# A change to a kernel

A Trainium2 kernel in Tile. Each change is traced through the code before it is run; then its result is given, and at the end why.

## The inputs

From the reference program:

~~~python
D_MODEL = 2048
BATCH = 1
SEQ = 512
DEPTH = 2
CHUNK = 64
N_A_LAYERS = DEPTH // 2
N_B_LAYERS = DEPTH - N_A_LAYERS
EPS = 1e-6
A_INNER = 2 * D_MODEL
A_HEADS = 8
A_DV = A_INNER // A_HEADS
A_QK = A_INNER // 2
A_DK = A_QK // A_HEADS
CONV_W = 4
A_COLS = 2 * A_QK + 3 * A_INNER + 2 * A_HEADS
A_V0 = 2 * A_QK
A_O0 = A_V0 + A_INNER
A_Z0 = A_O0 + A_INNER
A_G0 = A_Z0 + A_INNER
B_HEADS = 16
B_DH = D_MODEL // B_HEADS
B_WIDTH = B_HEADS * B_DH
LEFT_CHUNKS = 8
BAND = (LEFT_CHUNKS + 1) * CHUNK
MAX_REL = 128
kernel_name = "yoco_mlstm_chunk_relpos_hybrid"
F32 = jnp.float32
_drawn_inputs = setup_inputs
def setup_inputs(seed: int = 0) -> dict:
    key = jax.random.key(seed)
    ks = jax.random.split(key, 24)
    def nrm(k, shape, fan):
        return jax.random.normal(k, shape, F32) * (fan ** -0.5)
    def small(k, shape, s):
        return jax.random.normal(k, shape, F32) * s
    x = jax.random.normal(ks[0], (BATCH, SEQ, D_MODEL), F32)
    c = jax.random.normal(ks[1], (BATCH, D_MODEL), F32)
    ada_w = 0.5 * nrm(ks[2], (DEPTH, D_MODEL, 3 * D_MODEL), D_MODEL)
    ada_b = small(ks[3], (DEPTH, 3 * D_MODEL), 0.02)
    g_pre = 1.0 + small(ks[4], (DEPTH, D_MODEL), 0.05)
    g_post = 1.0 + small(ks[5], (DEPTH, D_MODEL), 0.05)
    a_w_in = nrm(ks[6], (N_A_LAYERS, D_MODEL, A_COLS), D_MODEL)
    a_conv_w = nrm(ks[7], (N_A_LAYERS, CONV_W, 2 * A_QK), CONV_W)
    a_conv_b = small(ks[8], (N_A_LAYERS, 2 * A_QK), 0.02)
    i_bias = small(ks[9], (N_A_LAYERS, A_HEADS), 0.1)
    f_bias = jnp.linspace(3.0, 6.0, A_HEADS, dtype=F32)[None, :] + small(ks[10], (N_A_LAYERS, A_HEADS), 0.1)
    a_gate_b = jnp.concatenate([i_bias, f_bias], axis=-1)
    a_g_head = 1.0 + small(ks[11], (N_A_LAYERS, A_INNER), 0.05)
    a_w_out = nrm(ks[12], (N_A_LAYERS, A_INNER, D_MODEL), A_INNER)
    kv_ada_w = 0.5 * nrm(ks[13], (D_MODEL, 2 * D_MODEL), D_MODEL)
    kv_ada_b = small(ks[14], (2 * D_MODEL,), 0.02)
    kv_g = 1.0 + small(ks[15], (D_MODEL,), 0.05)
    kv_w = nrm(ks[16], (D_MODEL, 2 * B_WIDTH), D_MODEL)
    b_w_in = nrm(ks[17], (N_B_LAYERS, D_MODEL, 2 * B_WIDTH), D_MODEL)
    b_rel = small(ks[18], (N_B_LAYERS, B_HEADS, 2 * MAX_REL + 1), 0.5)
    b_w_out = nrm(ks[19], (N_B_LAYERS, B_WIDTH, D_MODEL), B_WIDTH)
    return {"x": x, "c": c, "ada_w": ada_w, "ada_b": ada_b, "g_pre": g_pre, "g_post": g_post,
            "a_w_in": a_w_in, "a_conv_w": a_conv_w, "a_conv_b": a_conv_b, "a_gate_b": a_gate_b,
            "a_g_head": a_g_head, "a_w_out": a_w_out, "kv_ada_w": kv_ada_w, "kv_ada_b": kv_ada_b,
            "kv_g": kv_g, "kv_w": kv_w, "b_w_in": b_w_in, "b_rel": b_rel, "b_w_out": b_w_out}
def setup_inputs(seed=0):
    import zlib
    import numpy as np
    out = dict(_drawn_inputs(seed))
    spreads = {}
    factors = {'a_conv_b': 8.0, 'a_g_head': 3.719, 'kv_ada_b': 3.282, 'kv_g': 5.639}
    for name, (base, spread) in spreads.items():
        noise = np.random.default_rng([zlib.crc32(name.encode()), seed]).standard_normal(out[name].shape)
        drawn = base * np.exp(spread * noise) if base else spread * noise
        out[name] = __import__('jax').numpy.asarray(drawn.astype(out[name].dtype))
    for name, factor in factors.items():
        out[name] = (out[name] * factor).astype(out[name].dtype)
    return out
~~~

## The kernel

This version passes the check below. Parts that the changes do not touch are left out, as marked.

~~~python
from contextlib import ExitStack
import numpy as np
import concourse.bass as bass
import concourse.tile as tile
from concourse import mybir
from concourse._compat import with_exitstack
F32 = mybir.dt.float32
F32R = mybir.dt.float32r
AF = mybir.ActivationFunctionType
ALU = mybir.AluOpType
AX = mybir.AxisListType
P = 128
D = 2048
S = 512
KT = D // P
NH = 8
DK = 256
DV = 512
INNER = 4096
V0 = 4096
O0 = V0 + INNER
Z0 = O0 + INNER
G0 = Z0 + INNER
BH = 16
EPS = 1e-6
NEG = -1.0e30
REL = 257
EXTW = 640
AHEAD = 300
# ... lines 30 to 36 stand in the diff
ATT_PAIRS = 8
UNITS = KT // 2
def unit_order(f):
    return [*range(f, f + 1), 0, *range(f + 1, UNITS), *range(1, f)] if f < UNITS else [*range(UNITS)]
def first_steps():
    out = [("lead", k, 0) for k in range(*BLOCKS[0])]
    for b, (k0, k1) in enumerate(BLOCKS):
        lead = list(range(*BLOCKS[b + 1])) if b + 1 < len(BLOCKS) else []
        later = [(h, ka) for h in range(1, FIRST) for ka in range(k0, k1, 2)]
        done = 0
# ... lines 47 to 52 left out
def stream():
# ... lines 54 to 68 left out
    for b, k, h in first_steps():
        add("a_w_in", [k] if b == "lead" else [k, k + 1], V0 + h * DV)
    for h in range(FIRST, NH):
        tile_b("a_w_in", V0 + h * DV)
    for h in range(NH):
        for c in (h * DK, V0 // 2 + h * DK):
# ... lines 75 to 77 left out
    for k0 in (0, KT):
        for pair, g in out_steps(k0):
            tile_b("a_w_out", g * 512, k0, k0 + KT)
    for _ in PAIRS:
        for g in range(2):
            tile_b("kv_w", D + g * 512)
    for i in range(UNITS):
        tile_s("kv_w", 2 * i * P, (2 * i + 1) * P, KEY_PAIRS[i])
    for g in range(2, 4):
        tile_b("kv_w", D + g * 512)
    for h in range(BH):
        tile_s("b_w_in", h * P, D + h * P, ATT_PAIRS)
    for g in range(3):
        tile_b("b_w_out", g * 512)
    for _ in PAIRS:
# ... lines 93 to 99 left out
KVB = CB + 96
GPRE = KVB + 32
GPOST = GPRE + 32
# ... lines 103 to 109 left out
def hybrid_trunk(ctx, tc, xT, xN, c, adaT, cols, wst, wg, ext, kc, out):
    nc = tc.nc
    order = stream()
    const = ctx.enter_context(tc.tile_pool(name="const", bufs=1))
    dram = ctx.enter_context(tc.tile_pool(name="scr", bufs=1, space=bass.MemoryType.DRAM))
    xp = ctx.enter_context(tc.tile_pool(name="xp", bufs=KT))
    psP = ctx.enter_context(tc.tile_pool(name="psP", bufs=5, space=bass.MemoryType.PSUM))
    psA = ctx.enter_context(tc.tile_pool(name="psA", bufs=3, space=bass.MemoryType.PSUM))
    def pool(name, bufs=1, **kw):
        return tc.tile_pool(name=name, bufs=bufs, reuse_waits="tile", **kw)
    wp = ctx.enter_context(tc.tile_pool(name="wp", bufs=3))
    ysc = dram.tile([NH, P, 4, S], F32, name="ysc")
    vrow = [dram.tile([4, P, S], F32, name=f"vrow{h}") for h in range(NH)]
    scd = dram.tile([D], F32, name="scd")
    gsc = dram.tile([2, NH, S], F32, name="gsc")
    xsc = dram.tile([4, P, D], F32, name="xsc")
# ... lines 126 to 137 left out
    ssq = const.tile([P, 16], F32, name="ssq")
    rsn = const.tile([P, 4], F32, name="rsn")
    ssum = const.tile([P, S], F32, name="ssum")
# ... lines 141 to 144 left out
    ident = kcs[:, 0:128]
# ... lines 146 to 158 left out
    def rawtile(name):
        return wp.tile([P, 1024], F32, tag="raw", name=name, bufs=3)
    def load():
        i, at, _ = wpos
        mat, units = order[i]
        n = sum(w for blocks, _ in units for _, _, w in blocks)
        raw = rawtile(f"wr{i}")[:, :n]
        nc.sync.dma_start(raw, wst[at : at + P * n].rearrange("(p n) -> p n", p=P))
        group.update(raw=raw, n=n, sums=None)
        sevens = [u for u, (_, seven) in enumerate(units) if seven]
        if sevens:
            t = wsp[0].tile([P, 1024], F32, tag="ws", name=f"ws{i}", bufs=2)
            us = slice(sevens[0], sevens[-1] + 1)
            r, t4 = (v.rearrange("p (u a b) -> p u a b", u=2, a=4)[:, us] for v in (raw, t))
# ... lines 173 to 181 left out
    def stage():
        i, at, u = wpos
# ... lines 184 to 187 left out
        with tc.high_priority(ahead[0]):
# ... lines 189 to 193 left out
            split(hi[:, :m], lo[:, :m], group["raw"][:, c0 : c0 + m])
# ... lines 195 to 198 left out
    def wpiece(want):
# ... lines 200 to 202 left out
        assert mat == want
        early = t is not None or AHEAD_ALL
        if early and wpos[0] < len(order):
            stage()
        staged.pop(0)
        if t is not None:
# ... lines 209 to 211 left out
    def mm(ps, a, b, start, stop):
        nc.tensor.matmul(ps, a, b, start=start, stop=stop)
    def mm3(ps, ah, al, bh, bl, start, stop):
        mm(ps, ah, bh, start, False)
        mm(ps, ah, bl, False, False)
        mm(ps, al, bh, False, stop)
    def proj_v(mat, k, n, pss, first, last):
        hi, lo = wpiece(mat)
        for m, ps in enumerate(pss):
            t = slice(m * P, (m + 1) * P)
            for j in range(n):
                w = slice(j * 512, (j + 1) * 512)
                mm3(ps, h1[k + j][:, 0, t], h1[k + j][:, 1, t], hi[:, w], lo[:, w], k + j == first, k + j == last)
    def proj_b(mat, xs, pss, ms=range(4), kts=KT, at={}, late=0):
        held = []
        for k0 in range(0, kts, 2):
# ... lines 228 to 230 left out
            if k0 >= kts - 2 * late and k0 < kts - 2:
                continue
            for group in [[pm] for pm in zip(pss, ms)] if k0 == kts - 2 else [list(zip(pss, ms))]:
                for ka, hi, lo in held:
                    for j in range(2):
                        k = ka + j
                        x = xs(k) if callable(xs) else xs[k]
                        w = slice(j * 512, (j + 1) * 512)
                        for ps, m in group:
                            t = slice(m * P, (m + 1) * P)
                            mm3(ps, x[:, 0, t], x[:, 1, t], hi[:, w], lo[:, w], k == 0, k == kts - 1)
            held.clear()
    def proj_s(mat, xs, ss, f, z1, z2, name, at={}):
        h0, h1_ = slice(0, 256), slice(256, 512)
        D, C, A, B = [newp(f"ps_{n}{name}") for n in "dcab"]
        begun = set()
        def acc(hi, lo, ps, cols, b, x, last=False):
            start = id(ps) not in begun
            begun.add(id(ps))
            w = slice(b * P, (b + 1) * P)
            mm3(ps[:, cols], hi[:, w], lo[:, w], x[:, 0, :], x[:, 1, :], start, last)
        def plain(k, hi, lo, halves=(0, 1)):
            for t in halves:
                for j in range(2):
                    acc(hi, lo, (A, B)[t], slice(0, S), 2 * j + t, xs[2 * k + j])
        def seven(k):
            s, x0, x1 = ss[k], xs[2 * k], xs[2 * k + 1]
            d = [(D, h0, 0, x0[:, :, h0]), (D, h1_, 5, s[1])]
# ... lines 259 to 275 left out
        for i in range(first, UNITS):
# ... lines 277 to 286 left out
            for step in steps:
                acc(*w, *step, end and (step[0] is B or step[1] is h1_))
        with tc.high_priority(AHEAD):
            nc.scalar.copy(z1[:, 0, :], D[:, h0])
            nc.vector.tensor_tensor(z2[:, 1, :], z1[:, 0, :], D[:, h1_], op=ALU.subtract)
# ... lines 292 to 299 left out
    def half_sums(raw, pl, tag, name, bufs):
        a11, a12, a21, a22 = (raw[:, i // 2, i % 2, :] for i in range(4))
# ... lines 302 to 306 left out
        for h in range(2):
            s = pl.tile([P, 2, S], F32R, tag=tag, name=f"{name}_{h}", bufs=bufs)
            split(s[:, 0, :], s[:, 1, :], raw[:, h].rearrange("p a t -> p (a t)"))
            out.append(s)
        return out[1][:, :, :256], out[1][:, :, 256:], out[0][:, :, :256], out[0][:, :, 256:]
    def three_sums(raw, pl, name, bufs):
        a11, a12, a21, a22 = (raw[:, i // 2, i % 2, :] for i in range(4))
# ... lines 314 to 319 left out
        split(s[:, 0, :].rearrange("p (a t) -> p a t", a=2), s[:, 1, :].rearrange("p (a t) -> p a t", a=2), raw[:, :, 1, :])
# ... lines 321 to 323 left out
    def newa(name):
        return psA.tile([P, S], F32, tag="a", name=name)
    def modulated(x, rstd, a, shift, hi, lo, tmp):
        nc.vector.scalar_tensor_tensor(tmp, x, a, rstd, op0=ALU.mult, op1=ALU.mult)
        nc.scalar.activation(hi, tmp, AF.Identity, bias=shift)
        nc.vector.scalar_tensor_tensor(lo, tmp, shift, hi.bitcast(F32), op0=ALU.add, op1=ALU.subtract)
    phA = ExitStack()
    tp = phA.enter_context(pool("t1", bufs=4, side="right"))
    mst = ExitStack()
    ap_ = mst.enter_context(pool("ada", side="right"))
    scB = ap_.tile([P, D], F32, name="scB")
    vst = ExitStack()
    vp = vst.enter_context(pool("va"))
    st = ExitStack()
    sp = st.enter_context(pool("start"))
# ... lines 339 to 341 left out
    def ada_load(i, j, p, n, pin=lambda ins: ins):
        at = p.tile([P, D // 2], F32, tag="ada", name=f"ada{i}_{j}", bufs=n)
        pin(nc.sync.dma_start(at, adaT[i, :, j * D // 2 : (j + 1) * D // 2]))
        return i, j, at
    def ada_sum(i, j, at, pin=lambda ins: ins):
        pin(nc.vector.tensor_tensor_reduce(
            at, at, scB[:, j * D // 2 : (j + 1) * D // 2], 1.0, mod[:, i : i + 1] if j else col(CB + i),
            ALU.mult, ALU.add, mod[:, i : i + 1]
        ))
    def amul_col(slot, scale_i, g_i):
        nc.vector.scalar_tensor_tensor(
            amul[:, slot : slot + 1], mod[:, scale_i : scale_i + 1], one_c, col(g_i), op0=ALU.add, op1=ALU.mult
# ... lines 354 to 356 left out
    pin = tc.keep_in_program_order
    crow = [tp.tile([P, S], F32, tag="t", name=f"crow{i}")[0:1] for i in range(4)]
# ... lines 359 to 361 left out
    rstd0 = ssum
# ... lines 363 to 372 left out
    for i in range(4):
        ps = newp(f"ps_c{i}")
        mm(ps, ones_f[0:1, :], crow[i], True, True)
        nc.scalar.activation(scB[:, i * S : (i + 1) * S], ps, AF.Silu)
    nc.sync.dma_start(scd.unsqueeze(0), scB[0:1, :])
    pss = newa("ps_x")
    def token_sums(x, first, last):
        for m in range(4):
            mm(pss[:, m : m + 1], x[:, m * P : (m + 1) * P], ones_f[:, 0:1], first and m == 0, last and m == 3)
    for q in range(4):
        pair = []
        for i in range(2):
# ... lines 385 to 387 left out
            pair.append(sq[:, 0, :])
        if q < 3:
            pin(nc.vector.tensor_tensor(pair[0], pair[0], pair[1], op=ALU.add))
            token_sums(pair[0], q == 0, False)
        else:
            token_sums(pair[0], False, False)
            token_sums(pair[1], False, True)
    rc = sp.tile([P, 4], F32, name="rc")
    nc.scalar.activation(rc, pss[:, 0:4], AF.Sqrt, bias=eps_c, scale=1.0 / D)
# ... lines 397 to 399 left out
    psr = newa("ps_rb")
    for m in range(4):
        dg = tp.tile([P, S], F32, tag="t", name=f"dg{m}")[:, :P]
        pin(nc.vector.tensor_scalar(dg, ident, rc[:, m : m + 1], None, op0=ALU.mult))
        mm(psr[:, m * P : (m + 1) * P], ones_f, dg, m == 0, m == 3)
# ... lines 405 to 409 left out
    va = [[vp.tile([P, S], F32, name=f"va{h}_{m}") for m in range(4)] for h in range(1, FIRST)]
    def rows_input(k):
# ... lines 412 to 414 left out
        amul_col(k, KT + k, GPRE + k)
        ht = xp.tile([P, 2, S], F32R, tag="x", name=f"h1_{k}")
        tmp = tp.tile([P, S], F32, tag="t", name=f"h1t_{k}")
        modulated(xt[k], rstd0 if k else psr, amul[:, k : k + 1], mod[:, k : k + 1], ht[:, 0, :], ht[:, 1, :], tmp)
        h1.append(ht)
    def keep_rows(h, m, ps):
        v = tp.tile([P, S], F32, tag="t", name=f"vk{h}_{m}")
        nc.scalar.copy(v, ps)
        nc.sync.dma_start(vrow[h][m], v)
    for b, k, h in first_steps():
# ... lines 425 to 429 left out
        if k == k0:
            ps = [newp(f"ps_l{h}_{k}")] + [newa(f"ps_l{h}_{k}_{m}") for m in range(1, 4)]
# ... lines 432 to 447 left out
    wsp.append(ctx.enter_context(tc.tile_pool(name="wsp", bufs=2, reuse_waits="tile")))
    hq = phA.enter_context(pool("hq"))
    bp = mst.enter_context(pool("ada1", side="right"))
    gst = ExitStack()
    hp = gst.enter_context(pool("gates", side="right"))
    graw = tp.tile([P, KT, 16], F32, tag="t", name="graw")
# ... lines 454 to 456 left out
    def gates():
        g_ps = newa("ps_g")
        for k in range(KT):
            for i in range(2):
                mm(g_ps[:32], gw[:, k, :], h1[k][:, i, :], k == 0 and i == 0, k == KT - 1 and i == 1)
        g32 = tp.tile([P, S], F32, tag="t", name="g32")
        nc.scalar.copy(g32[:32], g_ps[:32])
        ps_i, ps_f = newa("ps_li"), newa("ps_f")
        mm(ps_i[:8], sel[:, 0:8], g32[:32], True, True)
        mm(ps_f[:8], sel[:, 8:16], g32[:32], True, True)
        f, u, w = (hp.tile([P, S], F32, name=f"gate_{t}")[:8] for t in "fuw")
        e = ssum[:8]
        gbi, gbf = cl[:8, GB : GB + 1], cl[:8, GB + 1 : GB + 2]
        nc.scalar.activation(f, ps_f[:8], AF.Identity, bias=gbf)
# ... lines 471 to 475 left out
        nc.vector.tensor_tensor(e, e, w, op=ALU.mult)
        nc.scalar.activation(u, u, AF.Ln)
        nc.vector.tensor_tensor(u, u, e, op=ALU.subtract)
        nc.vector.scalar_tensor_tensor(f, f, 0.0, u, op0=ALU.min, op1=ALU.subtract)
        on = tp.tile([P, S], F32, tag="t", name="gate_one")[:8]
        nc.vector.memset(on, 1.0)
        nc.vector.tensor_tensor_scan(u, on, f, 0.0, ALU.mult, ALU.add)
        nc.vector.scalar_tensor_tensor(e, ps_i[:8], gbi, u, op0=ALU.add, op1=ALU.subtract)
        nc.vector.tensor_tensor_scan(w, e, e, 0.0, ALU.max, ALU.max)
        nc.vector.tensor_scalar(on, w, -1.0, None, op0=ALU.mult)
        nc.sync.dma_start(gsc[0], on)
# ... lines 487 to 495 stand in the diff
        nc.scalar.activation(acc, ps, AF.Identity, bias=col(CBIAS + ch), scale=col(CW + 96 + ch))
        for d in range(1, 4):
            nc.vector.scalar_tensor_tensor(
                acc[:, d:], ps[:, : S - d], col(CW + 32 * (3 - d) + ch), acc[:, d:], op0=ALU.mult, op1=ALU.add
            )
        nc.scalar.activation(acc, acc, AF.Silu)
        t = hp.tile([P, 2, S], F32R, tag="qk", name=f"qk_{name}", bufs=4)
        split(t[:, 0, :], t[:, 1, :], acc)
        return t
    def sums(ps, x, name):
        t = hp.tile([P, 2, S], F32R, tag="qk", name=f"sp_{name}", bufs=4)
        split(t[:, 0, :], t[:, 1, :], x)
        mm(ps, ones_r, t[:, 0, :], True, False)
        mm(ps, ones_r, t[:, 1, :], False, True)
    half_cols = [2 * KT + i for i in range(KT)] + [96 + i for i in range(32)][:HALF_KV]
    pending = [(i, j) for i in half_cols for j in range(2)]
    loaded = []
    def background(n):
        for a in loaded:
            ada_sum(*a, tc.keep_in_program_order)
        loaded.clear()
        for b, (i, j) in enumerate(pending[:n]):
# ... lines 518 to 542 stand in the diff
    def gates_out(layer, a=0, b=KT):
        gg = ggate[:, layer * KT + a : layer * KT + b]
        c0 = 48 * layer + 2 * KT
        g0 = GPOST + layer * KT
        nc.vector.tensor_tensor(gg, mod[:, c0 + a : c0 + b], cl[:, g0 + a : g0 + b], op=ALU.mult)
        ps = newa(f"ps_gg{layer}_{a}")
        nc.tensor.transpose(ps[: b - a, :P], gg, ident)
        row = tp.tile([P, S], F32, tag="t", name=f"gg{layer}_{a}")[: b - a, :P]
        nc.scalar.copy(row, ps[: b - a, :P])
        nc.sync.dma_start(ggd[layer, a:b], row)
    h1s = []
    def head_sums():
# ... lines 555 to 561 left out
        a, b = slice(0, 256), slice(256, 512)
# ... lines 563 to 568 left out
    def head_splits():
# ... lines 570 to 574 left out
        a, b = slice(0, 256), slice(256, 512)
# ... lines 576 to 580 left out
    def pair(c, name, at={}):
        z1, z2 = (acp.tile([P, 2, 256], F32, tag="so", name=f"{name}_{i}", bufs=6) for i in range(2))
        proj_s("a_w_in", h1, h1s, HEAD_PAIRS, z1, z2, name, at)
        return [z.rearrange("p a t -> p (a t)") for z in (z1, z2)]
    def scores(h, j, qk, pr, nm, nmd, tot):
        n = S - P * j
        t0 = min(P * j, 256)
        ps = newa(f"ps_s{h}_{j}")
        for kk in range(2):
            q, k = qk[kk], qk[2 + kk]
            s = slice(j * P, (j + 1) * P)
            mm3(ps[:, : S - t0], k[:, 0, s], k[:, 1, s], q[:, 0, t0:], q[:, 1, t0:], kk == 0, kk == 1)
        psn = ps[:, P * j - t0 : S - t0]
        e = tp.tile([P, S], F32, tag="t", name=f"e{h}_{j}")
        a = aT[:, j, h : h + 1]
        nc.scalar.activation(e[:, 0:P], nmd[:, j, :], AF.Exp, bias=a)
        if n > P:
            nc.scalar.activation(e[:, P:n], nm[:, P * (j + 1) :], AF.Exp, bias=a)
        if j < 3:
            nc.vector.scalar_tensor_tensor(e[:, :n], psn, DK**-0.5, e[:, :n], op0=ALU.mult, op1=ALU.mult)
            t = hp.tile([P, 2, n], F32R, tag=f"p{j}", name=f"p{h}_{j}")
            split(t[:, 0, :], t[:, 1, :], e[:, :n])
        else:
            t = hp.tile([P, n], F32, tag=f"p{j}", name=f"p{h}_{j}")
            nc.vector.scalar_tensor_tensor(t, psn, DK**-0.5, e[:, :n], op0=ALU.mult, op1=ALU.mult)
        pr.append(t)
        if j == 0:
            tot.append(e)
        else:
            nc.vector.tensor_tensor(
                tot[0][:, P * j :], tot[0][:, P * j :], e[:, :n] if j < 3 else t, op=ALU.add
            )
    for h in range(FIRST, NH):
# ... lines 614 to 619 stand in the diff
        proj_b("a_w_in", lambda k: h1[k], pv, at=at)
# ... lines 621 to 627 stand in the diff
                background(3)
            gates_out(0)
            mst.close()
            hrst = ExitStack()
            hr = hrst.enter_context(pool("hr", bufs=4, side="right"))
    head_splits()
    head_sums()
    head_splits()
    assert len(h1s) == HEAD_PAIRS
    hrst.close()
    hst = ExitStack()
    acp = hst.enter_context(pool("acc"))
    hp = hst.enter_context(pool("head"))
    ones_r = hp.tile([P, P], F32R, name="ones_r")
# ... lines 642 to 654 stand in the diff
        nmd = hp.tile([P, 4, P], F32, tag="nmd", name=f"nmd{h}")
        nc.sync.dma_start(nm, gsc[0, h].partition_broadcast(P))
        nc.sync.dma_start(em, gsc[1, h].partition_broadcast(P))
        nc.gpsimd.tensor_tensor(
            nmd, nm.rearrange("p (a b) -> p a b", a=4), maskd.unsqueeze(1).to_broadcast([P, 4, P]), op=ALU.add
        )
        pr, tot, v = [], [], []
        def rows_back(m):
            if m == 3:
                t = hp.tile([P, S], F32, tag="v3", name=f"v{h}_{m}")
                nc.sync.dma_start(t, vrow[h][m])
            else:
                raw = tp.tile([P, S], F32, tag="t", name=f"vr{h}_{m}")
                nc.sync.dma_start(raw, vrow[h][m])
                t = hp.tile([P, 2, S], F32R, tag="qk", name=f"v{h}_{m}", bufs=4)
                split(t[:, 0, :], t[:, 1, :], raw)
            v.append(t)
        score = [lambda j=j: scores(h, j, qk, pr, nm, nmd, tot) for j in range(4)]
        fetch = [lambda m=m: rows_back(m) for m in range(4)]
# ... lines 674 to 679 stand in the diff
            nc.vector.tensor_tensor(o, o, sz, op=ALU.mult)
            so.append(o)
        tot = tot[0]
        den = newa(f"ps_d{h}")
        sums(den, tot, f"d{h}")
        dd = tp.tile([P, S], F32, tag="t", name=f"dd{h}")
        nc.scalar.activation(dd, den, AF.Abs)
        nc.vector.tensor_tensor(dd, dd, em, op=ALU.max)
        nc.scalar.activation(dd, dd, AF.Square, scale=EPS**0.5)
        sqs = hp.tile([P, S], F32, tag="nmd", name=f"sqs{h}")
        for i in range(4):
            d = slice(i * P, (i + 1) * P)
            ps = newa(f"ps_n{h}_{i}")
            for j in range(3):
                mm3(ps[:, P * j :], v[j][:, 0, d], v[j][:, 1, d], pr[j][:, 0, :], pr[j][:, 1, :], j == 0, False)
            mm(ps[:, 384:], v[3][:, d], pr[3], False, True)
            if i == 0:
                nc.scalar.activation(sqs, ps, AF.Square)
            else:
                sq = tp.tile([P, S], F32, tag="t", name=f"sq{h}_{i}")
                nc.scalar.activation(sq, ps, AF.Square)
                nc.vector.tensor_tensor(sqs, sqs, sq, op=ALU.add)
            nc.vector.scalar_tensor_tensor(so[i], ps, col(GHEAD + 4 * h + i), so[i], op0=ALU.mult, op1=ALU.mult)
        ps = newa(f"ps_q{h}")
        sums(ps, sqs, f"q{h}")
        nc.vector.scalar_tensor_tensor(dd, ps, 1.0 / DV, dd, op0=ALU.mult, op1=ALU.add)
        nc.vector.tensor_scalar(dd, dd, 1e-34, 1e35, op0=ALU.max, op1=ALU.min)
        nc.scalar.activation(dd, dd, AF.Sqrt)
        nc.vector.reciprocal(dd, dd)
        for i in range(4):
            nc.vector.tensor_tensor(so[i], so[i], dd, op=ALU.mult)
            nc.sync.dma_start(ysc[h, :, i, :], so[i])
    def amul_cols(a, m, g):
# ... lines 713 to 718 stand in the diff
    scp = tst.enter_context(pool("sch", side="right"))
    tp = tst.enter_context(pool("t2", bufs=3, side="right"))
    nst = ExitStack()
    np_ = nst.enter_context(pool("turn", bufs=6, side="right"))
    rst = [ExitStack(), ExitStack()]
    rp = [rst[i].enter_context(pool(f"rp{i}", side="right")) for i in (1, 0)][::-1]
    yst = ExitStack()
    yp = yst.enter_context(pool("yin", bufs=3))
    ys = []
    def y_tile(k):
        while len(ys) <= k:
# ... lines 730 to 743 stand in the diff
    def evac(ps, m, g, dst):
        nc.vector.tensor_tensor(dst, ps, gb, op=ALU.mult)
        nc.scalar.activation(newa(f"sqy{m}_{g}"), ps, AF.Square, accum_out=ssq[:, 4 * m + g : 4 * m + g + 1])
    def row_rstd(m):
        r = rsn[:, m : m + 1]
        nc.vector.reduce_sum(r, ssq[:, 4 * m : 4 * m + 4], axis=AX.X)
# ... lines 750 to 763 stand in the diff
        row_rstd(m)
    def key_input(k, tmp, t):
        w = t.stop - t.start
        nc.scalar.activation(tmp, tmp, AF.Identity, bias=mod[:, 96 + k : 97 + k], scale=amul[:, KT + k : KT + k + 1])
        if len(hkv) <= k:
            hkv.append(xp.tile([P, 2, S], F32R, tag="x", name=f"hkv{k}"))
        split(hkv[k][:, 0, t], hkv[k][:, 1, t], tmp)
    def turned(pair, gs, use):
        ms = PAIRS[pair]
        t = slice(2 * P * pair, 2 * P * (pair + 1))
        for g in gs:
            xn = []
            for i, m in enumerate(ms):
                n = np_.tile([P, S], F32, tag="n", name=f"xn{m}_{g}")
                nc.vector.tensor_scalar(n, yt[m][g], rsn[:, m : m + 1], None, op0=ALU.mult)
                xn.append(n)
            for kk in range(2):
                k = 4 * g + 2 * kk
                ps = newa(f"ps_x{pair}_{k}")
                for j in range(2):
                    for i in range(2):
                        c0 = (2 * j + i) * P
                        nc.tensor.transpose(
                            ps[:, c0 : c0 + P], xn[i][:, (2 * kk + j) * P : (2 * kk + j + 1) * P], ident
                        )
                keep = np_.tile([P, 2, 2 * P], F32, tag="n", name=f"xk{pair}_{k}")
                nc.scalar.copy(keep.rearrange("p a t -> p (a t)"), ps)
                nc.sync.dma_start(nsc[pair][k // 2].rearrange("p (a t) -> p a t", a=2), keep)
                if use:
                    for j in range(2):
                        key_input(k + j, ps[:, j * 2 * P : (j + 1) * 2 * P], t)
    def kept(k):
        tmp = tp.tile([P, 2, 2, 2 * P], F32, tag="f", name=f"xt{k}", bufs=2)
        for pair in range(2):
            nc.sync.dma_start(tmp[:, pair], nsc[pair][k].rearrange("p (a t) -> p a t", a=2))
        return tmp
    hkv = []
    yr = [rp[m // 2].tile([P, D], F32, name=f"y{m}") for m in range(4)]
    yt = [[yr[m][:, g * S : (g + 1) * S] for g in range(4)] for m in range(4)]
    def rows(k0, g, ms, at):
        ps = [newp(f"ps_y{k0}_{g}_{m}") for m in ms]
        proj_b("a_w_out", lambda k: y_tile(k0 + k), ps, ms=ms, at=at)
        with tc.high_priority(AHEAD):
            for p, m in zip(ps, ms):
                if k0 == 0:
                    nc.scalar.copy(yt[m][g], p)
                else:
                    y = yt[m][g]
                    nc.vector.tensor_tensor(y, y, p, op=ALU.add)
                    nc.scalar.activation(newa(f"sqy{m}_{g}"), y, AF.Square, accum_out=ssq[:, 4 * m + g : 4 * m + g + 1])
                    nc.vector.tensor_tensor(y, y, gb, op=ALU.mult)
    step = [0]
    def first_half():
        step[0] += 1
        y_half()
        if step[0] % 2:
            y_half()
    def keyed(k):
        for kk in (k // 2, k // 2 + 1):
            tmp = tp.tile([P, S], F32, tag="t", name=f"xp{kk}")
            nc.gpsimd.dma_start(tmp, nsc[0][kk])
            for i in range(2):
                key_input(2 * kk + i, tmp[:, 2 * P * i : 2 * P * (i + 1)], slice(0, 2 * P))
    for g in range(4):
        rows(0, g, range(4), {k: first_half for k in range(0, KT, 2)})
    for pair, g in out_steps(KT):
        gate_row(0, g)
# ... lines 831 to 848 stand in the diff
        for i, (p, m) in enumerate(zip(pv, ms)):
            if g < 2:
                v = tp.tile([P, S], F32, tag="t", name=f"v{g}_{m}")
            else:
                if i % 2 == 0:
                    z = zp.tile([P, 2, S], F32, tag="z", name=f"v{g}_{m}")
                v = z[:, i % 2, :]
            nc.scalar.copy(v, p)
            nc.sync.dma_start(vsc[g][m], v)
# ... lines 858 to 862 left out
    def input_sums(n=1):
        for _ in range(n):
            late = len(hs) == KT // 2
            k = len(h2s) if late else len(hs)
# ... lines 867 to 871 left out
            raw = fetched.pop(0)
            for i in range(2):
                c = 2 * k + i
                r = raw[:, :, i, :]
                shift, a = (48 + c, 2 * KT + c) if late else (96 + c, KT + c)
                nc.scalar.activation(r, r, AF.Identity, bias=mod[:, shift : shift + 1], scale=amul[:, a : a + 1])
            if late:
                h2s.append(three_sums(raw, kq, f"h2s{k}", ATT_PAIRS))
            else:
                hs.append(half_sums(raw, kp, "k", f"hs{k}", KT))
    residual(2)
# ... lines 883 to 889 stand in the diff
        if pair == 0:
            rst[1].close()
            nst.close()
            kst = ExitStack()
            kp = kst.enter_context(pool("kp", bufs=KT))
# ... lines 895 to 913 stand in the diff
        n = -(-ATT_PAIRS // 2)
        ks = [k for k in range((g - 2) * n, min((g - 1) * n, ATT_PAIRS))]
        values(g, range(4), {2 + 4 * i: input_sums for i, k in enumerate(ks)})
    h2 = []
    for k in range(0, KT, 2):
        raw = kept(k // 2)
        for i in range(2):
            c = k + i
            h2.append(xp.tile([P, 2, S], F32R, tag="x", name=f"h2_{c}"))
            r = raw[:, :, i, :]
            nc.vector.tensor_scalar(
                r, r, amul[:, 2 * KT + c : 2 * KT + c + 1], mod[:, 48 + c : 49 + c], op0=ALU.mult, op1=ALU.add
            )
        if k // 2 < ATT_PAIRS:
            nc.vector.tensor_tensor(raw[:, 1, 0, :], raw[:, 1, 0, :], raw[:, 1, 1, :], op=ALU.subtract)
            h2s[k // 2][0] = h2[k][:, :, 256:]
        for i in range(2):
            hi, lo = (h2[k + i][:, j, :].rearrange("p (a t) -> p a t", a=2) for j in range(2))
            split(hi, lo, raw[:, :, i, :])
    zst.close()
    tst.close()
    tail = ExitStack()
    at = tail.enter_context(pool("att", side="right"))
    kv = []
    def fetch(h):
        t = at.tile([P, 2, S], F32, tag="kv", name=f"kv{h}", bufs=3)
        nc.sync.dma_start(t[:, 0, :], ksc[h // 2][:, h % 2, :])
        d = slice((h % 4) * P, (h % 4 + 1) * P)
        nc.sync.dma_start(t[:, 1, :].rearrange("p (a t) -> p a t", a=4), vsc[h // 4][:, :, d].rearrange("m p t -> p m t"))
        kv.append(t)
    fetch(0)
    def queries(h, mid):
# ... lines 946 to 952 left out
        split(q[:, 0, :], q[:, 1, :], qz[:, P:S])
        sz = qz[:, S:]
        nc.scalar.activation(sz, sz, AF.Silu)
        k = at.tile([P, 2, S], F32R, tag="kk", name=f"k{h}")
        split(k[:, 0, :], k[:, 1, :], kv[h][:, 0, :])
        bias = at.tile([P, S], F32, tag="b", name=f"bias{h}")
        b0 = bsc[h]
        nc.sync.dma_start(bias, bass.AP(b0.tensor, b0.offset + P - 1, [[EXTW - 1, P], [1, S]]))
        nc.vector.memset(bias[:64, 448:512], NEG)
# ... lines 962 to 991 stand in the diff
            else:
                t = at.tile([P, n], F32, tag=f"pt{j}", name=f"pt{h}_{j}")
                nc.scalar.copy(t, ps[:, :n])
            pts.append(t)
        v = at.tile([P, 2, 384], F32R, tag="vv", name=f"vv{h}")
        split(v[:, 0, :], v[:, 1, :], kv[h][:, 1, :384])
        return pts, v
    def mixed(h, pts, v, sz):
        ps = newa(f"ps_o{h}")
        for j in range(3):
            d = slice(P * j, P * (j + 1))
            mm3(ps[:, P * j :], v[:, 0, d], v[:, 1, d], pts[j][:, 0, :], pts[j][:, 1, :], j == 0, False)
        mm(ps[:, 384:], kv[h][:, 1, 384:], pts[3], False, True)
        nc.vector.tensor_tensor(sz, ps, sz, op=ALU.mult)
        nc.sync.dma_start(y2c[h // 2][:, h % 2, :], sz)
    qs, ptv, szs = {}, {}, {}
    def attend(h, pr):
        if h > 1:
            mixed(h - 2, *ptv.pop(h - 2), szs.pop(h - 2))
        if 0 < h <= BH:
            pr.extend(weights(h - 1, *qs.pop(h - 1)))
    for h in range(BH):
        pr = []
        qs[h], szs[h] = queries(h, lambda: attend(h, pr))
        if h:
            ptv[h - 1] = flipped(h - 1, pr)
    ast.close()
    ost = ExitStack()
    op = [ost.enter_context(pool("op0", bufs=8))]
    tp = ost.enter_context(pool("t3", bufs=2))
    gp = ost.enter_context(pool("gate"))
    scB = gp.tile([P, D], F32, name="scG")
    nc.sync.dma_start(scB, scd.partition_broadcast(P))
    yo = [[] for _ in range(4)]
    x2 = []
    def last_rows():
        tail.close()
        op.append(ost.enter_context(pool("op1", bufs=8)))
        rp = ost.enter_context(pool("x2", bufs=8))
# ... lines 1031 to 1035 left out
    pr = []
    def turn_last():
        ptv[BH - 1] = flipped(BH - 1, pr)
    ending = {2: lambda: attend(BH, pr), 6: turn_last, 8: lambda: attend(BH + 1, None)}
    y2 = []
    def y2_tile(k):
        while len(y2) <= k:
            i = len(y2)
            raw = wsp[0].tile([P, 2, S], F32, tag="ws", name=f"y2r{i}", bufs=2)
            nc.sync.dma_start(raw, y2c[i // 2])
            for j in range(2):
                t = xp.tile([P, 2, S], F32R, tag="x", name=f"y2_{i + j}")
                split(t[:, 0, :], t[:, 1, :], raw[:, j, :])
                y2.append(t)
        return y2[k]
    def finish(m):
        rs = row_rstd(m)
        for g in range(4):
            y = yo[m][g]
            nc.vector.scalar_tensor_tensor(y, y, rs, x2[m][g], op0=ALU.mult, op1=ALU.add)
            nc.sync.dma_start(out[m, :, g * S : (g + 1) * S], y)
    left = {g: [(80 + 4 * g + i, j) for i in range(4) for j in range(2)] for g in range(4)}
    held = []
    def last_gates(g, n):
        for i, j, at in held:
            nc.vector.tensor_tensor_reduce(
                at, at, scB[:, j * D // 2 : (j + 1) * D // 2], 1.0, mod[:, i : i + 1] if j else col(CB + i),
                ALU.mult, ALU.add, mod[:, i : i + 1]
            )
        held.clear()
# ... lines 1066 to 1087 stand in the diff
            with tc.high_priority(AHEAD):
                for p, m in zip(ps, pair):
                    yo[m].append(op[g // 2].tile([P, S], F32, tag="o", name=f"yo{m}_{g}"))
                    evac(p, m, g, yo[m][g])
        if g == 0:
            last_rows()
    finish(2)
    finish(3)
    assert wpos[0] == len(order) and not staged
    ost.close()
def layouts(x, c, ada_w, ada_b, g_pre, g_post, a_w_in, a_conv_w, a_conv_b, a_gate_b, a_g_head,
# ... lines 1099 to 1103 left out
    xN = np.ascontiguousarray(x[0].reshape(4, P, D))
    adaT = np.concatenate([ada_w[0].T, ada_w[1].T, kv_ada_w.T], 0).reshape(128, P, D)
# ... lines 1106 to 1110 left out
    assert cols.shape == (P, NCOL)
# ... lines 1112 to 1128 left out
    return {
        "xT": xT, "xN": xN, "c": np.ascontiguousarray(c[0]), "adaT": np.ascontiguousarray(adaT), "cols": np.ascontiguousarray(cols),
        "wst": wst, "wg": wg, "ext": ext, "kc": kc,
    }
def kernel(**inputs):
# ... lines 1134 to 1140 left out
    args.append(nc.dram_tensor("out", (4, P, D), F32, kind="ExternalOutput").ap())
# ... lines 1142 to 1144 left out
    return r.results[0]["out"].reshape(1, S, D)
~~~

## The check

Each version is built for the chip and then run in the instruction-level simulator with its race detector on. The run must end, and the outputs must be finite and agree with the reference within bounds. A version can fail by a data race, a semaphore race, a deadlock, NaN or inf, wrong values, a read of memory that it has not written, or a refusal by the build. The simulator fills memory that was never written with NaN and refuses most reads of bytes that still belong to an earlier tile. Tile gives a tile its slot at its first write; tiles of one tag take their slots in the order in which the code first writes them, while other ready work may be reordered; a deadlock over slots is found when the kernel is built.

## Change 1, to the kernel above

~~~diff
--- before.py
+++ after.py
@@ -30,7 +30,8 @@
 PAIRS = [(0, 1), (2, 3)]
 BLOCKS = [(0, 2), (2, 6), (6, 10), (10, 14), (14, 16)]
 FIRST = 4
-HALF_KV = 16
+HALF_KV = 8
+QUARTERS = 16
 AHEAD_ALL = False
 KEY_PAIRS = [6, 7, 8, 8, 8, 8, 8, 8]
 HEAD_PAIRS = 6
@@ -487,9 +488,10 @@
         nc.vector.tensor_tensor(w, u, w, op=ALU.add)
         nc.scalar.activation(w, w, AF.Exp, scale=-1.0)
         nc.sync.dma_start(gsc[1], w)
+    def gates_turned():
         pt = newa("ps_at")
         for j in range(4):
-            nc.tensor.transpose(pt[:, j * 8 : j * 8 + 8], e[:, j * P : (j + 1) * P], ident[:8, :8])
+            nc.tensor.transpose(pt[:, j * 8 : j * 8 + 8], ssum[:8, j * P : (j + 1) * P], ident[:8, :8])
         nc.vector.tensor_copy(aT.rearrange("p a b -> p (a b)"), pt[:, :32])
     def conv(ps, ch, name):
         acc = tp.tile([P, S], F32, tag="t", name=f"cv_{name}")
@@ -518,25 +520,29 @@
             p, bufs = (ap_, ADA_BUFS) if b < ADA_BUFS else (bp, 1)
             loaded.append(ada_load(i, j, p, bufs, tc.keep_in_program_order))
         del pending[:n]
-    late_cols = [*range(96 + HALF_KV, 128)], [*range(48, 64)], [*range(64, 80)]
+    heads_end = 96 + HALF_KV + QUARTERS
+    late_cols = [*range(heads_end, 128)], [*range(48, 64)], [*range(64, 80)]
+    quarters = [(j, i) for j in range(4) for i in range(96 + HALF_KV, heads_end)]
     halves = [(j, i) for cs in late_cols for j in range(2) for i in cs]
     sch = [None, None]
     begun = []
-    def late_half(tile=None):
+    def late_part(parts, w, sc, tile=None):
         for j, i, t in begun:
             tc.keep_in_program_order(nc.vector.tensor_tensor_reduce(
                 t, t, sch[1], 1.0, mod[:, i : i + 1] if j else col(CB + i), ALU.mult, ALU.add, mod[:, i : i + 1]
             ))
         begun.clear()
-        if not halves or tile is None:
+        if not parts or tile is None:
             return
-        j, i = halves.pop(0)
-        if sch[0] != j:
-            sch[:] = j, scp.tile([P, D // 2], F32, tag="sc", name=f"sch{i}_{j}")
-            nc.sync.dma_start(sch[1], scd[j * D // 2 : (j + 1) * D // 2].partition_broadcast(P))
-        t = tile(f"al{j}_{i}")
-        tc.keep_in_program_order(nc.sync.dma_start(t, adaT[i, :, j * D // 2 : (j + 1) * D // 2]))
+        j, i = parts.pop(0)
+        if sch[0] != (j, w):
+            sch[:] = (j, w), sc([P, w], F32, tag="sc", name=f"sch{w}_{i}_{j}")
+            nc.sync.dma_start(sch[1], scd[j * w : (j + 1) * w].partition_broadcast(P))
+        t = tile([P, w], F32, tag="al", name=f"al{w}_{j}_{i}")
+        tc.keep_in_program_order(nc.sync.dma_start(t, adaT[i, :, j * w : (j + 1) * w]))
         begun.append((j, i, t))
+    def late_half(tile=None):
+        late_part(halves, D // 2, scp.tile, tile)
     def add_at(at, more):
         for k, f in more.items():
             at[k] = f if k not in at else lambda f=f, g=at[k]: (g(), f())
@@ -614,6 +620,8 @@
         at = {k: lambda k=k: background((3, 2)[k // 2 % 2]) for k in range(0, KT, 2)}
         if h == FIRST:
             add_at(at, {8: gates})
+        if h == FIRST + 1:
+            add_at(at, {2: gates_turned})
         if h == NH - 1:
             at = {k: lambda: (head_splits(), head_sums()) for k in range(2, KT, 2)}
         pv = [newp(f"ps_v{h}_{m}") for m in range(4)]
@@ -621,7 +629,7 @@
         with tc.high_priority(AHEAD):
             for m in range(4):
                 keep_rows(h, m, pv[m])
-        if h == FIRST:
+        if h == FIRST + 1:
             gst.close()
         if h == NH - 2:
             while loaded or pending:
@@ -642,13 +650,16 @@
     nc.vector.memset(ones_r.bitcast(F32), 1.0)
     maskd = hp.tile([P, P], F32, name="maskd")
     nc.sync.dma_start(maskd, kc[:, 144:272])
+    def quarter():
+        late_part(quarters, S, lp1.tile, lp2.tile)
+    lp1, lp2 = hst.enter_context(pool("lsc")), hst.enter_context(pool("lal", bufs=2))
     for h in range(NH):
         for i in (2 * h, 2 * h + 1):
             nc.sync.dma_start(bsc[i], ext[i].partition_broadcast(P))
         chs = [2 * h, 2 * h + 1, 16 + 2 * h, 16 + 2 * h + 1]
         qk = []
         for i in (0, 2):
-            zs = pair((i // 2) * (V0 // 2) + h * DK, f"zq{h}_{i}")
+            zs = pair((i // 2) * (V0 // 2) + h * DK, f"zq{h}_{i}", {4: quarter})
             qk += [conv(zs[j], chs[i + j], f"{h}_{i + j}") for j in range(2)]
         nm = hp.tile([P, S], F32, tag="nm", name=f"nm{h}")
         em = ssum
@@ -674,6 +685,7 @@
         hooks = [{6: score[0]}, {1: score[1], 4: score[2], 7: score[3]}, {1: fetch[0], 3: fetch[1], 5: fetch[2], 7: fetch[3]}, {}]
         so = []
         for i in range(4):
+            add_at(hooks[i], {k: quarter for k in ((4,), (3, 6), (2,), (2, 5))[i]})
             o, sz = pair(O0 + h * DV + i * P, f"zo{h}_{i}", hooks[i])
             nc.scalar.activation(o, o, AF.Sigmoid)
             nc.scalar.activation(sz, sz, AF.Silu)
@@ -713,6 +725,8 @@
         nc.vector.scalar_tensor_tensor(
             amul[:, a : a + KT], mod[:, m : m + KT], one_c, cl[:, g : g + KT], op0=ALU.add, op1=ALU.mult
         )
+    quarter()
+    assert not quarters
     hst.close()
     phA.close()
     tst = ExitStack()
@@ -730,14 +744,14 @@
             h, q = divmod(len(ys), 4)
             with tc.high_priority(AHEAD):
                 raw = yp.tile([P, 2, S], F32, tag="yr", name=f"yr{h}_{q}", bufs=2)
-                nc.sync.dma_start(raw, ysc[h, :, q : q + 2, :])
+                nc.gpsimd.dma_start(raw, ysc[h, :, q : q + 2, :])
                 for i in range(2):
                     t = xp.tile([P, 2, S], F32R, tag="x", name=f"y{h}_{q + i}")
                     split(t[:, 0, :], t[:, 1, :], raw[:, i, :])
                     ys.append(t)
         return ys[k]
     def y_half():
-        late_half(lambda name: yp.tile([P, D // 2], F32, tag="al", name=name, bufs=3))
+        late_half(lambda *a, **kw: yp.tile(*a, **kw, bufs=3))
     gb = ssum
     def gate_row(layer, g):
         nc.sync.dma_start(gb, ggd[layer, 4 * g : 4 * g + 4, :].rearrange("k p -> (k p)").partition_broadcast(P))
@@ -750,14 +764,19 @@
         nc.scalar.activation(r, r, AF.Sqrt, bias=eps_c, scale=1.0 / D)
         nc.vector.reciprocal(r, r)
         return r
+    xrs = {}
+    def residual_rows(m):
+        p, tag = (tp, "f") if m % 2 == 0 else (np_, "xr")
+        xrs[m] = [p.tile([P, 2 * S], F32, tag=tag, name=f"xr{m}_{i}", bufs=2) for i in range(2)]
+        for i in range(2):
+            nc.vector.tensor_copy(xrs[m][i][:, 0:1], ssq[:, 4 * m + 2 : 4 * m + 3])
+            nc.gpsimd.dma_start(xrs[m][i], xN[m, :, 2 * i * S : 2 * (i + 1) * S])
     def residual(m):
         rs = row_rstd(m)
         for i in range(2):
             d = slice(2 * i * S, 2 * (i + 1) * S)
-            xr = tp.tile([P, 2 * S], F32, tag="f", name=f"xr{m}_{i}", bufs=2)
-            nc.sync.dma_start(xr, xN[m, :, d])
             y = yr[m][:, d]
-            nc.vector.scalar_tensor_tensor(y, y, rs, xr, op0=ALU.mult, op1=ALU.add)
+            nc.vector.scalar_tensor_tensor(y, y, rs, xrs[m][i], op0=ALU.mult, op1=ALU.add)
             for g in (2 * i, 2 * i + 1):
                 nc.scalar.activation(newa(f"sqx{m}_{g}"), yt[m][g], AF.Square, accum_out=ssq[:, 4 * m + g : 4 * m + g + 1])
             nc.sync.dma_start(xsc[m, :, d], y)
@@ -831,18 +850,24 @@
         at = {}
         if pair is None:
             at = {k: first_half for k in range(0, KT, 2)}
+        elif pair == 0:
+            if g == 3:
+                residual_rows(0)
+                residual_rows(1)
+            at = {k: y_half for k in range(2, KT, 4)}
         elif pair == 1 and g == 2:
-            late_half()
+            y_half()
+            assert not halves, len(halves)
+            amul_cols(2 * KT, 48 + KT, GPRE + KT)
             amul_cols(KT, 96 + KT, KVG)
             at = {0: lambda: residual(0), 2: lambda: residual(1), 12: lambda: turned(0, [0], False)}
         elif pair == 1:
             at = {2 * i - 2: lambda i=i: turned(0, [i], False) for i in range(1, 4)}
             at |= {6 + 2 * i: lambda i=i: keyed(4 * i) for i in range(4)}
+            add_at(at, {k: lambda m=m: residual_rows(m) for k, m in ((2, 2), (6, 3))})
         rows(KT, g, range(4) if pair is None else PAIRS[pair], at)
     yst.close()
     rst[0].close()
-    def kv_half():
-        late_half(lambda name: alp.tile([P, D // 2], F32, tag="al", name=name))
     def values(g, ms, at={}):
         pv = [newp(f"ps_kv{g}_{m}") for m in ms]
         proj_b("kv_w", hkv, pv, ms=ms, at=at)
@@ -883,7 +908,7 @@
     residual(3)
     for pair, ms in enumerate(PAIRS):
         for g in range(2):
-            turn = {4 * i: lambda i=i: turned(1, [i], True) for i in range(4)} if pair == 0 and g == 1 else {}
+            turn = {2 + 4 * i: lambda i=i: turned(1, [i], True) for i in range(4)} if pair == 0 and g == 1 else {}
             if pair:
                 turn = {k: input_sums for k in (2, 6, 12)}
             values(g, ms, turn)
@@ -895,19 +920,14 @@
     summer[0] = nc.gpsimd
     zst = ExitStack()
     zp = zst.enter_context(pool("zp", bufs=2, side="right"))
-    alp = zst.enter_context(pool("late", bufs=1, side="right"))
     for i in range(KT // 2):
         z = zp.tile([P, 4, 256], F32, tag="z", name=f"zk{i}")
         ready = len(hs)
         at = {4: input_sums} if ready < KT // 2 else {}
-        add_at(at, {k: kv_half for k in (0, 2, 4)})
         assert ready == KEY_PAIRS[i]
         proj_s("kv_w", hkv, hs, ready, z[:, 0:2, :], z[:, 2:4, :], f"k{i}", at)
         nc.sync.dma_start(ksc[i].rearrange("p a t -> p (a t)"), z.rearrange("p a t -> p (a t)"))
     kst.close()
-    late_half()
-    assert not halves, len(halves)
-    amul_cols(2 * KT, 48 + KT, GPRE + KT)
     ast = ExitStack()
     kq = ast.enter_context(pool("kq"))
     for g in range(2, 4):
@@ -962,30 +982,36 @@
         return (qz[:, :P], q, k, bias), sz
     def weights(h, q0, q, k, bias):
         mx = at.tile([P, 12], F32, tag="mx", name=f"mx{h}", bufs=2)
-        pr = []
+        pr, pss = [], [None] * 4
+        both = newa(f"ps_s{h}_0")
+        for i in (0, 2, 1, 3):
+            n = P * (i + 1)
+            ps = both[:, :P] if i == 0 else both[:, P:] if i == 2 else newa(f"ps_s{h}_{i}")[:, :n]
+            if i == 0:
+                mm(ps, q0, kv[h][:, 0, :P], True, True)
+            else:
+                t = slice(P * (i - 1), P * i)
+                mm3(ps, q[:, 0, t], q[:, 1, t], k[:, 0, :n], k[:, 1, :n], True, True)
+            pss[i] = ps
         for i in range(4):
             n = P * (i + 1)
-            ps = newa(f"ps_s{h}_{i}")
-            if i == 0:
-                mm(ps[:, :n], q0, kv[h][:, 0, :P], True, True)
-            else:
-                t = slice(P * (i - 1), P * i)
-                mm3(ps[:, :n], q[:, 0, t], q[:, 1, t], k[:, 0, :n], k[:, 1, :n], True, True)
             s = at.tile([P, n], F32, tag=f"s{i}", name=f"s{h}_{i}")
             m, l, r = (mx[:, 3 * i + j : 3 * i + j + 1] for j in range(3))
-            nc.vector.tensor_tensor_reduce(s, ps[:, :n], bias[:, S - n :], -1.0, 3e38, ALU.add, ALU.min, m)
+            nc.vector.tensor_tensor_reduce(s, pss[i], bias[:, S - n :], -1.0, 3e38, ALU.add, ALU.min, m)
             nc.scalar.activation(s, s, AF.Exp, bias=m, scale=-1.0, accum_out=l)
             nc.vector.reciprocal(r, l)
             nc.vector.tensor_scalar(s, s, r, None, op0=ALU.mult)
             pr.append(s)
         return pr
     def flipped(h, pr):
-        pts = []
+        pts, pss = [], [newa(f"ps_t{h}_{j}") for j in range(3)]
+        pss = [pss[0], pss[1], pss[2], pss[2][:, 256:]]
+        for j in range(4):
+            for i in range(j, 4):
+                nc.tensor.transpose(pss[j][:, P * (i - j) : P * (i - j + 1)], pr[i][:, P * j : P * (j + 1)], ident)
         for j in range(4):
             n = S - P * j
-            ps = newa(f"ps_t{h}_{j}")
-            for i in range(j, 4):
-                nc.tensor.transpose(ps[:, P * (i - j) : P * (i - j + 1)], pr[i][:, P * j : P * (j + 1)], ident)
+            ps = pss[j]
             if j < 3:
                 t = at.tile([P, 2, n], F32R, tag=f"pt{j}", name=f"pt{h}_{j}")
                 split(t[:, 0, :], t[:, 1, :], ps[:, :n])
@@ -1066,22 +1092,20 @@
         for i, j in left[g][:n]:
             held.append(ada_load(i, j, gp, 2))
         del left[g][:n]
-    def gates_end(g):
-        last_gates(g, 0)
-        gates_out(1, 4 * g, 4 * g + 4)
     for g in range(4):
         for pair in [range(4)] if g < 3 else PAIRS:
             ps = [newp(f"ps_y1_{g}_{m}") for m in pair]
             hooks = {4: lambda: finish(0), 6: lambda: finish(1)} if pair == PAIRS[1] else {} if g else dict(ending)
             if g < 2:
                 add_at(hooks, {k: lambda g=g: last_gates(g, 2) for k in range(0, 8, 2)})
-                add_at(hooks, {8: lambda g=g: gates_end(g)})
+                add_at(hooks, {8: lambda g=g: last_gates(g, 0), 12: lambda g=g: gates_out(1, 4 * g, 4 * g + 4)})
             if g == 1:
                 add_at(hooks, {k: lambda: last_gates(2, 2) for k in range(10, 16, 2)})
             if g == 2:
                 last_gates(2, 2)
-                add_at(hooks, {2: lambda: gates_end(2)} | {k: lambda: last_gates(3, 2) for k in range(4, 12, 2)})
-                add_at(hooks, {12: lambda: gates_end(3)})
+                add_at(hooks, {2: lambda: last_gates(2, 0)} | {k: lambda: last_gates(3, 2) for k in range(4, 12, 2)})
+                add_at(hooks, {6: lambda: gates_out(1, 8, 12)})
+                add_at(hooks, {12: lambda: last_gates(3, 0), 14: lambda: gates_out(1, 12, 16)})
             proj_b("b_w_out", y2_tile, ps, ms=pair, at=hooks, late=3 if pair == PAIRS[1] else 0)
             if pair != PAIRS[1]:
                 gate_row(1, g)
~~~

### Trace

**Step 1. Hunks in order.**
- - a. `HALF_KV` 16 to 8, new `QUARTERS = 16`: columns of `mod` summed by `background` and by `quarter`.
- b. `gates_turned` split off; it reads `ssum[:8]`, writes PSUM tag "a" and `aT`.
- c. `late_part` replaces the body of `late_half`; new list `quarters`; `late_cols[0]` starts at 120.
- d. `gates_turned` hooked at h=5, k=2; `gst.close()` moved to h=5.
- e. `quarter`, pools `lsc` (1 buf) and `lal` (2 bufs), hooks in `pair`.
- f. `quarter()` and `assert not quarters` after the head loop.
- g. The `ysc` read moves to the gpsimd queue; `y_half` passes tag "al".
- h. `residual_rows`: tags "f" (`tp`) and "xr" (`np_`), a one-column copy from `ssq`, a gpsimd DMA.
- i. Hooks in the `out_steps(KT)` loop; `amul_cols(2 * KT, ...)` moved up.
- j. `kv_half`, pool `late` removed; `turned(1)` hooks shifted by 2.
- k. `weights`: two score blocks share bank `both`.
- l. `flipped`: three PSUM tiles, j=3 shares the third.
- m. `gates_out(1, ...)` hooks delayed.

**Step 2. Coverage of `mod` (a, c).** `background` sums 32..47 and 96..103. `heads_end` = 96+8+16 = 120, so `quarters` covers 104..119 with j=0..3: 64 entries. `halves` covers 120..127, 48..63, 64..79: 40 columns, 80 entries. No column is dropped. The list is j-major, so j=0 seeds from `col(CB + i)` before j=1..3 read `mod[:, i]`.

**Step 3. Quarter calls (e, f).** Per head: 2 from the qk pairs, plus 1+2+1+2 = 6, so 8; over 8 heads, 64. New keys are 4; 3, 6; 2; 2, 5. Existing keys reach 7 and include 1, 3, 5, so `proj_s` fires keys across that range; the firing lines are left out. None collides with an existing key in the same dict. Call 65 reduces the last entry and returns on `not parts`. The assert holds.

Does a reduce meet the wrong `sch`? Call 16 loads (0,119). Call 17 first reduces it with `sch[1]` of j=0, then replaces `sch` for j=1. The reduce stands before the replacement, so the single `lsc` slot is released by an earlier instruction. The key `(j, w)` separates (3,512) from the later (0,1024). Slices `j*512:(j+1)*512` end at 2048 = D.

**Step 4. Space in the head phase.** `lsc` adds 2 KiB, `lal` 4 KiB: 6 KiB per partition. The total cannot be formed, since pool lines are left out. `gst` stays open one head longer and still closes at h=5, before `mst.close()` at h=6, so the right side unwinds in order.

**Step 5. `gates_turned` (b, d).** `e = ssum[:8]`, so the same bytes are read. Who writes `ssum` between `gates` (h=4, k=8) and h=5, k=2? `background`, `proj_b` and `keep_rows` do not. The next writer is `dma_start(em, ...)` in the head loop, after the transposes. `aT` is first read in `scores`, also later.

**Step 6. Half calls (g, i).** `first_half` runs 8 times per `rows`, giving 8+4 = 12 `y_half` calls. The four k0=0 groups give 48. `out_steps` is left out. The branches `pair == 1 and g == 2` and `elif pair == 1` indicate g=0,1 whole and g=2,3 per pair. Check against the passing code: its `halves` held 16+16+16 = 48 columns, 96 entries; `kv_half` took 24, leaving 72 = 48+24, which is two whole groups. Now: 72, plus pair 0 at k=2,6,10,14 for g=2,3: 8 more, total 80. All 80 entries are loaded provided both pair-0 steps precede (1,2). The passing code needs that too, since `residual(0)` in (1,2) sums all four `ssq` columns of m=0. The `y_half()` in (1,2) flushes the last entry with `halves` empty. Both `amul_cols` then read finished columns 64..79 and 112..127.

**Step 7. The copy in `residual_rows` (h, i).** `residual_rows(0)` and `(1)` at (0,3) read `ssq` columns 2 and 6, written by `accum_out` in step (0,2). `residual_rows(2)`, `(3)` at (1,3) read columns 10 and 14, written in (1,2). All are written first. The DMA then overwrites the whole tile, a write after write that Tile orders. The later rewrite of `ssq` in `residual` follows these reads.

**Step 8. Slots of "f" and "xr".** Tag "f", 2 slots: xr0_0, xr0_1 at (0,3); released by `residual(0)` at (1,2), k=0; xr2_0, xr2_1 at (1,3), k=2; released by `residual(2)` before `kept` needs the tag. Could `kept` write in between? `input_sums` is first hooked in `values`, after `residual(2)`. Tag "xr": xr1 released by `residual(1)` at (1,2), k=2; xr3 written at (1,3), k=6, read by `residual(3)` before `nst.close()`. For their slots, the vector copies into xr2 and xr3 wait on a release by an earlier vector instruction. The gpsimd DMAs of `y_tile` and `keyed` share the queue; their slots are freed by splits that do not depend on xr tiles. No cycle appears. Shapes and dtypes match, and no gpsimd operand lies in PSUM.

Space here: "xr" adds 2×4 KiB to `turn`, living through the `a_w_out` phase beside `yr` (32 KiB) and `yin`. The total cannot be formed from the printed pools; the question stays open.

**Step 9. `turned(1)` shift (j).** Hooks at k=2,6,10,14 of `values(1, pair 0)`. That projection reads token columns 0..255 of `hkv`; `turned(1)` writes 256..511, first read in the pair-1 calls. The shift is harmless.

**Step 10. `weights` (k).** i=0 fills `both[:, :128]` with one matmul, start and stop. i=2 has n=384 and fills columns 128..511, exactly the bank. The Trainium skill, PSUM — Partial Sum Buffer, states that a first matmul clears the written bits of the whole bank but not the data. The i=0 group is complete before i=2 starts, so no partial sum is overwritten. Allocations on "a": `both`, s1, s3, three against `bufs=3`. All matmuls precede the vector reads of `both`, and Tile serialises two engines on one bank within a tensor. Are other "a" tiles live? `mixed` runs before and its `ps` is released by its own multiply; `flipped` runs after `queries`. The waits are on earlier work.

**Step 11. `flipped` (l).** j=0 uses 512 columns, j=1 384, j=2 columns 0..255 of the third tile, j=3 columns 256..383. Disjoint, fp32, nothing accumulates. `ps[:, :n]` for j=3 has n=128 from offset 256. The three slots are freed by the reads in `weights`, which precede.

**Step 12. Last gates (m).** g=0,1: loads at 0,2,4,6 (8 entries), flush at 8, `gates_out` at 12, before `gate_row`. Group 2: loads at 10,12,14 of g=1 and the direct call, flush at k=2, out at 6. Group 3: loads at 4,6,8,10, flush at 12, out at 14. `gates_out` at g=0, k=12 takes an "a" slot after `attend(BH + 1)` at 8 released its own.

**Step 13. Weighing.** Counts, first writes and slot orders close on printed lines. What stays open is space: 6 KiB in the head phase and 8 KiB in `turn`, neither summable. The riskiest new access is the read of `both[:, :P]` after the second group's start, closed by `mm(ps, q0, ..., True, True)` being complete. The forecast is a pass, with a refusal for space as the remaining risk.

Verdict before the run: it passes the check (chance of passing: 66 in 100).

### Result

The version passed the check. It also gave the right result on a Trainium2 chip.

## Why change 1 passed

A near version produced NaN or inf:

~~~text
NonfiniteError: ggd_100 has 65536 nan elements, 100%
~~~

From that version to this one:

~~~diff
--- before.py
+++ after.py
@@ -1104,5 +1104,6 @@
             if g == 2:
                 last_gates(2, 2)
-                add_at(hooks, {2: lambda: last_gates(2, 0), 6: lambda: gates_out(1, 8, 12)} | {k: lambda: last_gates(3, 2) for k in range(4, 12, 2)})
+                add_at(hooks, {2: lambda: last_gates(2, 0)} | {k: lambda: last_gates(3, 2) for k in range(4, 12, 2)})
+                add_at(hooks, {6: lambda: gates_out(1, 8, 12)})
                 add_at(hooks, {12: lambda: last_gates(3, 0), 14: lambda: gates_out(1, 12, 16)})
             proj_b("b_w_out", y2_tile, ps, ms=pair, at=hooks, late=3 if pair == PAIRS[1] else 0)
~~~

The easiest place to break was the hook table of g=2 in the last projection. Group 2's eight entries are loaded at k=10, 12, 14 of g=1 and by the direct `last_gates(2, 2)`, and flushed at k=2. Group 3 is loaded at `range(4, 12, 2)`, keys 4, 6, 8, 10. `gates_out(1, 8, 12)` also sits at key 6, so two hooks share that key.

The rule comes from the code. `add_at` chains a new hook behind an existing one: `f if k not in at else lambda f=f, g=at[k]: (g(), f())`. The dict operator `|` keeps only the right-hand value of a repeated key. This version registers `add_at(hooks, {6: lambda: gates_out(1, 8, 12)})` in a call of its own, so k=6 runs `last_gates(3, 2)` and then `gates_out`.

The near version put key 6 on the left of `|`, where `last_gates(3, 2)` replaced it. `ggd[1, 8:12]` was then never written, and `gate_row(1, 2)` broadcast it into `gb`: 4 rows × 128 values × 128 partitions = 65536 elements, all NaN fill, which matches "65536 nan elements, 100%" on `ggd_100`. The message does not name the slice, but `ggd[1, 8:12]` is the only slice that loses its writer in the diff, and `gate_row(1, 2)` is its only printed reader. On a chip that DMA would read whatever the DRAM tile held (not run).

The trace in hindsight. Step 12 decided it: group 3 loads "at 4,6,8,10" and group 2 goes "out at 6", both true. It did not remark that both use key 6, nor cite the chaining in `add_at` that lets both fire, so the closing line went unnamed; step 13 ranked `both[:, :P]` riskiest instead. One clause of step 8 is false: the splits that free the slots of `keyed` do depend on xr tiles, since `keyed` loads `nsc[0]`, which `turned(0)` builds from rows to which `residual(0)` and `residual(1)` added xr0 and xr1. Those tiles are written and read earlier in the code, so its conclusion of no cycle stands. Steps 3 and 6 rested on left-out lines: the hook firing in `proj_s`, and the order of `out_steps`, inferred from the branches. The successful build settles both asserts, the slot orders of steps 8, 10 and 11, and the space doubts of steps 4 and 8.

To carry over. When a change moves a hook to a new step in a schedule built from dicts, list the keys of every merged dict and check that a repeated key goes through the chaining helper rather than `|`. Then confirm that each slice of the scratch tile still has a writer that fires before its reader.
